# A change to a kernel

A Trainium2 kernel in Tile. Each change is traced through the code before it is run; then its result is given, and at the end why.

## The inputs

From the reference program:

~~~python
D_MODEL = 1024
BATCH = 1
SEQ = 256
DEPTH = 2
D_MIX = D_MODEL
HEAD_DIM = 64
A_HEADS = 4
A_WIDTH = A_HEADS * HEAD_DIM
A_CHUNK = 128
B_HEADS = 8
B_DK = 64
B_DV = 64
B_WIDTH = B_HEADS * B_DV
B_CONV = 4
B_CHUNK = 64
C_HEADS = 4
C_DK = 32
C_DV = 64
C_KEY = C_HEADS * C_DK
C_WIDTH = C_HEADS * C_DV
C_RANK = 16
C_TAU = 16.0
C_CHUNK = 64
D_FF = 2816
ALPHA = (2.0 * DEPTH) ** 0.25
BETA_INIT = (8.0 * DEPTH) ** -0.25
EPS = 1e-5
SPLITS = (A_WIDTH, A_WIDTH,
          3 * B_WIDTH, B_WIDTH, B_HEADS, B_HEADS,
          C_KEY, C_KEY, C_WIDTH, C_WIDTH, C_RANK)
D_IN = sum(SPLITS)
DEPTH_2 = 1
MIX_WIDTH = D_MODEL
A_WIDTH_2 = MIX_WIDTH // 2
B_WIDTH_2 = MIX_WIDTH - A_WIDTH_2
A_HEADS_2 = A_WIDTH_2 // HEAD_DIM
B_HEADS_2 = B_WIDTH_2 // (2 * HEAD_DIM)
DIL_PATTERNS = ((128, 1), (512, 4), (2048, 16))
BAND_BLOCK = 128
Q_BLOCK = 128
N_EXPERTS = 32
TOP_K = 4
D_FF_2 = D_MODEL
SWIGLU_LIMIT = 7.0
SWIGLU_ALPHA = 1.702
MOE_BLOCK = 128
RMS_EPS = 1e-6
def setup_inputs(seed=0):
    out = dict(first_inputs(seed))
    for name, value in second_inputs(seed + 1).items():
        if name != "x":
            out[name + "_2"] = value
    return out
def setup_inputs(seed=0):
    import zlib
    import numpy as np
    out = dict(_drawn_inputs(seed))
    spreads = {}
    factors = {'sgu_ln_g': 5.6,
     'sgu_ln_b': 8.0,
     'gla_gate_up': 2.705,
     'gla_gate_b': 5.015,
     'gla_norm_g': 2.787,
     'norm1_g_2': 3.433,
     'a_q_norm_g_2': 8.0,
     'a_k_norm_g_2': 8.0,
     'b_q_norm_g_2': 6.852,
     'b_k_norm_g_2': 6.672,
     'lambda_q1_2': 62.232,
     'lambda_k1_2': 200.0,
     'lambda_q2_2': 3.185,
     'diff_norm_g_2': 4.298,
     'b_router_2': 17.279,
     'b_gate_up_2': 38.856,
     'b_down_2': 48.944,
     'norm2_g_2': 2.814}
    for name, (base, spread) in spreads.items():
        noise = np.random.default_rng([zlib.crc32(name.encode()), seed]).standard_normal(out[name].shape)
        drawn = base * np.exp(spread * noise) if base else spread * noise
        out[name] = jnp.asarray(drawn.astype(out[name].dtype))
    for name, factor in factors.items():
        out[name] = (out[name] * factor).astype(out[name].dtype)
    return out
~~~

## The kernel

This version passes the check below. Parts that the changes do not touch are left out, as marked.

~~~python
import itertools
import math
from contextlib import ExitStack
import concourse.bass as bass
import concourse.tile as tile
from concourse import mybir
from concourse._compat import with_exitstack
F32 = mybir.dt.float32
F32R = mybir.dt.float32r
AF = mybir.ActivationFunctionType
OP = mybir.AluOpType
AX = mybir.AxisListType
PSUM = bass.MemoryType.PSUM
P = 128
D = 1024
KD = D // P
# ... lines 17 to 21 left out
def drain(steps):
    for _ in steps:
# ... lines 24 to 26 left out
class Kernel:
# ... lines 28 to 45 left out
    def n(self, s):
        self.uid += 1
        return f"{s}_{self.uid}"
# ... lines 49 to 52 left out
    def consts(self):
# ... lines 54 to 57 left out
        self.xT = self.xp.tile([P, KD, 2 * T], F32R, tag="xT", name="xT")
# ... lines 59 to 81 left out
        self.after = c.tile([P, P], F32, name="after")
        nc.vector.scalar_tensor_tensor(self.after, io, 0.0, self.same, op0=OP.is_lt, op1=OP.mult)
# ... lines 84 to 125 left out
    def up_block(self, w, ab, h, l):
        nc = self.nc
        for k in range(KD):
            nc.tensor.matmul(w[:, ab], h[:, k], self.xT[:, k], start=(k == 0), stop=False)
            nc.tensor.matmul(w[:, ab, :T], l[:, k], self.xT[:, k, :T], start=False, stop=(k == KD - 1))
    def conv_block(self, w, h, l):
        mm = self.nc.tensor.matmul
        for k in range(KD):
# ... lines 134 to 136 left out
            mm(w, l[:, k], xh, start=False, stop=(k == KD - 1))
    def up_block_t(self, w, ab, h, l, t):
        half = lambda x: x.rearrange("p (s i) -> p s i", s=2)[:, :, t * P : (t + 1) * P]
        for k in range(KD):
            self.nc.tensor.matmul(half(w[:, ab]), h[:, k], half(self.xT[:, k]), start=(k == 0), stop=False)
            self.nc.tensor.matmul(half(w[:, ab]), l[:, k], half(self.xT[:, k]), start=False, stop=(k == KD - 1))
    def split(self, v, low=None, pools=None):
# ... lines 144 to 147 left out
        nc.scalar.activation(h, v, AF.Copy)
# ... lines 149 to 156 left out
    def rstd(self, pool, var, eps, scale=1.0):
# ... lines 158 to 160 left out
        nc.vector.tensor_scalar(e, var, scale, eps, op0=OP.mult, op1=OP.add)
# ... lines 162 to 164 left out
    def rstd_wide(self, pool, var, eps, scale):
# ... lines 166 to 168 left out
        nc.vector.tensor_scalar(e, var, scale, eps, op0=OP.mult, op1=OP.add)
        nc.scalar.activation(r, e, AF.Ln)
        nc.scalar.activation(r, r, AF.Exp, scale=-0.5)
# ... lines 172 to 175 left out
    def to_T(self, src, t, ks=range(KD), psum=None):
        nc = self.nc
        ks = list(ks)
        for at in range(0, len(ks), 4):
# ... lines 180 to 187 left out
            nc.scalar.activation(h, v, AF.Copy)
            nc.vector.tensor_tensor(l, v, h.bitcast(F32), op=OP.subtract)
    def residual(self, acc, t, scale):
        for q in range(2):
            x = self.xn[t][:, q * 512 : (q + 1) * 512]
            self.nc.vector.scalar_tensor_tensor(acc[q], x, scale, acc[q], op0=OP.mult, op1=OP.add)
    def add_norm(self, pool, t, acc, eps, g, b, y):
        nc = self.nc
        st = pool.tile([P, 2, 6], F32, tag="ln_s", name=self.n("st"), bufs=2)
        for h in range(2):
            nc.vector.bn_stats(st[:, h], acc[h])
# ... lines 199 to 202 left out
        for h, s in enumerate(hs):
            nc.vector.scalar_tensor_tensor(y[:, s], acc[h], mv[:, 0:1], g[:, s], op0=OP.subtract, op1=OP.mult)
# ... lines 205 to 215 left out
    def ffn(self, w1, w3, w2, ln_g, ln_b, defer=2, extra=2, ahead=None, then=None, hook={}, after=None):
# ... lines 217 to 220 left out
        with self.tc.tile_pool(name=self.n("ffn"), bufs=2, reuse_waits="tile") as pool:
            acc = [[self.bank() for _ in range(2)] for _ in range(2)]
            def up(c):
                halves, hl = ahead if c == 0 else (self.up_pieces(w1, w3, c), None)
                gT = pool.tile([P, 2, 2 * T], F32R, tag="gT", name=self.n("gT"), bufs=3)
                for j in range(2):
# ... lines 227 to 235 left out
                    nc.scalar.activation(tmp, w[:, :, T:], AF.Copy)
# ... lines 237 to 242 left out
                    nc.scalar.activation(gT[:, j, :T], gf, AF.Copy)
                    nc.vector.tensor_tensor(gT[:, j, T:], gf, gT[:, j, :T].bitcast(F32), op=OP.subtract)
                return gT
            def products(gT, j, t, q, h, l, first, stop):
                gh = gT[:, j, t * P : (t + 1) * P]
                gl = gT[:, j, T + t * P : T + (t + 1) * P]
                mm = lambda g, w, start, stop: nc.tensor.matmul(acc[t][q], g, w[:, 0, q * 512 : (q + 1) * 512], start=start, stop=stop, skip_group_check=True)
# ... lines 250 to 252 left out
            def down(c, gT):
# ... lines 254 to 256 left out
                for j in range(2):
                    h, l = self.split(r[:, j : j + 1], pools=pools if c >= NCH - extra else None)
                    if late:
                        kept.append((gT, j, h, l))
                    for t in range(1 if late else 2):
                        for q in range(2):
                            products(gT, j, t, q, h, l, c == 0 and j == 0, (c in (0, NCH - 1)) and j == 1)
                        if c == 0 and j == 1:
                            self.residual(acc[t], t, 2.0 * ALPHA)
            def norm(t):
                self.add_norm(pool, t, acc[t], 4e-5, g_row, b_row, pool.tile([P, D], F32, tag="ln_y", name=self.n("y"), bufs=1))
            kept, prev = [], None
            for c in range(NCH):
# ... lines 270 to 273 left out
                hook.get(c, lambda: None)()
# ... lines 275 to 303 left out
    def natural(self, srcs, n, parts=None):
        w, hl = self.wide(), list(parts or ())
        def products(ks, t):
            for k in ks:
# ... lines 308 to 312 left out
                self.nc.tensor.matmul(w[:, t, :n], xl, h, start=False, stop=(k == KD - 1))
        if parts:
            for t in range(2):
                products(range(KD), t)
# ... lines 317 to 351 left out
    def mixing(self, l, ahead, after):
        nc, a, tc = self.nc, self.a, self.tc
        cols = lambda c0, c1: a["w_in"][l][:, c0:c1]
        with tc.tile_pool(name=self.n("mix"), bufs=1, reuse_waits="tile") as mp, tc.tile_pool(name=self.n("md"), bufs=1, space=bass.MemoryType.DRAM) as dp:
# ... lines 356 to 360 left out
            nc.scalar.activation(n1, w[:, :, :288], AF.Copy)
# ... lines 362 to 377 left out
            next(gla)
            zs = [mp.tile([P, 512], F32, name=f"zs{t}") for t in range(2)]
            sgu = self.sgu(cols)
            def gates():
# ... lines 382 to 385 left out
                yield
            acc = []
            def out(ks):
                acc.extend(self.wide() for _ in range(2))
                for k0 in ks:
                    for t in range(2):
                        self.to_T(self.mix[t], t, range(k0, k0 + 2))
                    yield from self.out_gemm(acc, a["w_out"][l], self.xT, (k0,), k0 == ks[0], False, ALPHA)
            fill = itertools.chain(gla, sgu, gates(), out((0, 6)))
            rest = lambda: next(fill, None)
# ... lines 396 to 406 left out
            def products(ks, t, qs):
                for k in ks:
                    xh, xl = (self.xT[:, k, at + t * P : at + (t + 1) * P] for at in (0, T))
                    for q in qs:
                        h, lo = (x[:, 0, q * 512 : (q + 1) * 512] for x in hl[k - 2])
                        for x, w, stop in ((xh, h, False), (xh, lo, False), (xl, h, k == 5)):
                            nc.tensor.matmul(acc[t][:, q], x, w, start=False, stop=stop, skip_group_check=True)
            def norm(t):
                self.add_norm(mp, t, [acc[t][:, 0], acc[t][:, 1]], 1e-5, g_row, b_row, self.b4("y"))
# ... lines 416 to 437 left out
    def out_gemm(self, acc, w, xT, ks, first, last, scale=None, gain=None):
        nc = self.nc
        for k0 in ks:
# ... lines 441 to 443 left out
            for j in range(2):
# ... lines 445 to 447 left out
                closed = start and scale is not None
                for t in range(2):
                    xh = xT[:, k, t * P : (t + 1) * P]
                    xl = xT[:, k, T + t * P : T + (t + 1) * P]
                    mm = lambda q, x, w, start, stop: nc.tensor.matmul(acc[t][:, q], x, w[:, 0, q * 512 : (q + 1) * 512], start=start, stop=stop, skip_group_check=True)
# ... lines 453 to 456 left out
                    if closed:
                        self.residual([acc[t][:, 0], acc[t][:, 1]], t, scale)
                self.beside()
                yield
# ... lines 461 to 463 left out
    def gate_out(self, o, gate, heads, dst):
# ... lines 465 to 471 left out
        r = self.rstd(self.mp, ss, 1e-5, scale=1.0 / 64)
        nc.vector.tensor_tensor(hv(dst), hv(sq), r[:, :, None].to_broadcast([P, heads, 64]), op=OP.mult)
    def sgu(self, cols):
# ... lines 475 to 478 left out
        for t in range(2):
# ... lines 480 to 489 left out
            uvs.append(uv)
        yield
        for t in range(2):
# ... lines 493 to 500 left out
            yield
    def gla_cols(self, cols):
# ... lines 503 to 507 left out
        for t in range(2):
            nc.scalar.activation(vr[t][:, :256], w[:, t, :256], AF.Copy)
        return vr
    def gla(self, n1, vr):
# ... lines 512 to 517 left out
        for t in range(2):
# ... lines 519 to 522 left out
            nc.scalar.activation(qkT[:, :, t], b[:, : 2 * P].rearrange("p (a i) -> p a i", a=2), AF.Copy)
            nc.scalar.activation(cgT[:, t], b[0:32, 2 * P : 3 * P], AF.Copy)
# ... lines 525 to 532 left out
        nc.scalar.activation(e, e, AF.Exp, scale=-1.0)
# ... lines 534 to 545 left out
        nc.scalar.activation(ki, b[:, 0:256], AF.Exp, scale=-1.0)
# ... lines 547 to 550 left out
        yield
# ... lines 552 to 564 left out
        yield
        S = [None] * 4
        for n in range(3):
            t, c = n // 2, n % 2
            r = slice(c * 64, c * 64 + 64)
            b = self.bank()
            nc.tensor.matmul(b[:, :256], kdec[r, t], vr[t][r, 0:256], start=True, stop=True)
            S[n + 1] = mp.tile([P, 256], F32, tag="gS", name=self.n("gS"), bufs=3)
            nc.vector.tensor_tensor(S[n + 1].rearrange("p (h i) -> p h i", h=4), b[:, :256].rearrange("p (h i) -> p h i", h=4),
                                    hd[:, :, None].to_broadcast([P, 4, 64]), op=OP.mult)
            if n:
                nc.vector.scalar_tensor_tensor(S[n + 1], S[n], eb[:, n * 64 + 63 : n * 64 + 64], S[n + 1], op0=OP.mult, op1=OP.add)
        yield
        for t in range(2):
            b = self.bank()
            for c in range(2):
                n = 2 * t + c
                r = slice(c * 64, c * 64 + 64)
                if n:
                    nc.tensor.matmul(b[r, :256], qd[:, n * 64 : n * 64 + 64], S[n], start=True, stop=False, skip_group_check=True)
                for h in range(4):
                    nc.tensor.matmul(b[r, h * 64 : h * 64 + 64], pT[r, t * 256 + h * 64 : t * 256 + h * 64 + 64], vr[t][r, h * 64 : h * 64 + 64],
                                     start=(n == 0 and h == 0), stop=True, skip_group_check=True)
            o = self.b2("go")[:, :256]
            nc.scalar.activation(o, b[:, :256], AF.Copy)
            self.gate_out(o, vr[t][:, 256:512], 4, self.mix[t][:, 768:1024])
            yield
    def conv(self, cols, b0, eng=None):
        nc, mp = self.nc, self.mp
        cw = lambda k, blk: self.pcol[:, k * 12 + blk : k * 12 + blk + 1]
        eng = eng or nc.vector
        o = self.b4("cv").rearrange("p (b i) -> p b i", b=4)
        for half in range(2):
            blk = b0 + 2 * half
            r = self.piece(cols(512 + blk * P, 512 + (blk + 2) * P).rearrange("(k p) f -> p k f", p=P))
            w = self.wide()
            for j in range(2):
                self.conv_block(w[:, 0, j * T : (j + 1) * T], *self.split(r[:, :, j * P : (j + 1) * P]))
            self.beside()
            pre = self.b2("pre").rearrange("p (b i) -> p b i", b=2)
            nc.scalar.activation(pre, w[:, 0].rearrange("p (b i) -> p b i", b=2), AF.Copy)
            cv = self.b2("cv").rearrange("p (b i) -> p b i", b=2)
            for j in range(2):
                eng.tensor_scalar(cv[:, j], pre[:, j], cw(3, blk + j), None, op0=OP.mult)
                for i in range(3):
                    eng.scalar_tensor_tensor(cv[:, j, 3 - i :], pre[:, j, : T - 3 + i], cw(i, blk + j), cv[:, j, 3 - i :], op0=OP.mult, op1=OP.add)
            nc.scalar.activation(o[:, 2 * half : 2 * half + 2], cv, AF.Silu)
        return o
    def unit(self, x, bias):
        nc = self.nc
        sq = self.b4("sq").rearrange("p (b i) -> p b i", b=4)
        nc.scalar.activation(sq, x, AF.Square)
        rs = self.b4("rs").rearrange("p (b i) -> p b i", b=4)
        for q in range(2):
            b = self.bank()
            for j in range(2):
                nc.tensor.matmul(b[:, j * T : (j + 1) * T], self.same, sq[:, 2 * q + j], start=True, stop=True)
            nc.scalar.activation(rs[:, 2 * q : 2 * q + 2], b.rearrange("p (b i) -> p b i", b=2), AF.Ln, bias=self.e6)
        nc.scalar.activation(rs, rs, AF.Exp, scale=-0.5, bias=bias)
        out = []
        for t in range(2):
            out.append(self.held("KQ", "KQ", 4).rearrange("p (b i) -> p b i", b=4))
            ts = slice(t * P, (t + 1) * P)
            nc.vector.tensor_tensor(out[t], x[:, :, ts], rs[:, :, ts], op=OP.mult)
        return out
    def ada_start(self):
        nc, a, sp = self.nc, self.a, self.modp
        ct = sp.tile([P, P], F32, name="ct")
        nc.gpsimd.memset(ct, 0.0)
        nc.gpsimd.dma_start(ct[0:8, :], a["c_2"].rearrange("o (k p) -> (o k) p", p=P))
        yield
        b = self.wide()[:, 0]
        nc.tensor.transpose(b[:, :P], ct, self.ident)
        sc = sp.tile([P, 8], F32, name="sc")
        nc.scalar.activation(sc, b[:, :8], AF.Silu)
        self.sc, self.mod = sc, []
    def ada(self, r, pool):
        nc, a, sp = self.nc, self.a, self.modp
        if r == 0:
            yield from self.ada_start()
        m = sp.tile([P, 512], F32, name=f"mod{r}")
        br = sp.tile([P, 512], F32, tag="modt", name=f"bada{r}")
# ... lines 647 to 663 stand in the diff
        nc.vector.tensor_tensor(m, w, br, op=OP.add)
        self.mod.append(m)
        yield
    def gain_rows(self, A, name, scratch):
        self.row_into(scratch, self.a[name])
        yield
        self.nc.vector.scalar_tensor_tensor(A, A, 1.0, scratch, op0=OP.add, op1=OP.mult)
        yield
    def mod_out(self):
        self.mods = self.ctx.enter_context(self.tc.tile_pool(name="mods", bufs=1, space=bass.MemoryType.DRAM)).tile([3, 4, 512], F32, name="mods")
        for r, m in enumerate(self.mod):
            for j in range(4):
                self.nc.gpsimd.dma_start(self.mods[r, j : j + 1], m[32 * j : 32 * j + 1, :])
    def mod_row(self, r, ix):
        src = self.mods[ix // 2, 2 * (ix % 2) : 2 * (ix % 2) + 2].rearrange("a f -> (a f)")
        self.nc.gpsimd.dma_start(r, bass.AP(tensor=src.tensor, offset=src.offset, ap=[[0, P], [1, D]]))
        return r
    def second_consts(self, sp):
        nc = self.nc
        I32 = mybir.dt.int32
        self.biasA = sp.tile([P, 8, 384], F32, name="biasA")
        self.biasB = sp.tile([P, 4, 384], F32, name="biasB")
        di, mi = (self.biasB[:, i].bitcast(I32) for i in range(2))
        tmp = self.raw.tile([P, 2048], F32, tag="raw", name=self.n("raw"))
        d, cnt, mf, neg, ln = (tmp[:, i * 384 : (i + 1) * 384] for i in range(5))
        nc.gpsimd.iota(di[:, 0:128], pattern=[[-1, 128]], base=0, channel_multiplier=1)
        nc.gpsimd.iota(di[:, 128:384], pattern=[[-1, 256]], base=128, channel_multiplier=1)
        nc.vector.tensor_copy(d, di)
        nc.vector.tensor_scalar(cnt, d, 128.0, None, op0=OP.is_le)
        for m in (3, 15):
            nc.vector.tensor_scalar(mi, di, m, None, op0=OP.bitwise_and)
            nc.vector.tensor_copy(mf, mi)
            nc.vector.scalar_tensor_tensor(cnt, mf, 0.0, cnt, op0=OP.is_equal, op1=OP.add)
        nc.vector.tensor_scalar(neg, d, 0.0, -1e30, op0=OP.is_lt, op1=OP.mult)
        nc.vector.tensor_scalar(ln, cnt, 1.0, -1e30, op0=OP.is_lt, op1=OP.mult)
        nc.vector.tensor_tensor(ln, ln, neg, op=OP.add)
        for at, val in ((2.0, math.log(2.0)), (3.0, math.log(1.5))):
            nc.vector.tensor_scalar(mf, cnt, at, val, op0=OP.is_ge, op1=OP.mult)
            nc.vector.tensor_tensor(ln, ln, mf, op=OP.add)
        for h in range(8):
            nc.vector.scalar_tensor_tensor(self.biasA[:, h], d, -(2.0 ** -(h + 1)), ln, op0=OP.mult, op1=OP.add)
        for h in range(4):
            nc.vector.scalar_tensor_tensor(self.biasB[:, h], d, -(2.0 ** (-2 * (h + 1))), neg, op0=OP.mult, op1=OP.add)
    def mod_norm(self, t, src, A, B, h, sq, psum=None):
        nc = self.nc
        ss = self.sp.tile([P, 1], F32, tag="mn_s", name=self.n("mn_s"), bufs=2)
        nc.scalar.activation(sq, src, AF.Square, accum_out=ss)
        r = self.rstd(self.sp, ss, 1e-6, scale=1.0 / D)
        hs = [slice(q * 512, (q + 1) * 512) for q in range(2)]
        for s in hs:
            nc.vector.tensor_tensor(h[:, s], src[:, s], A[:, s], op=OP.mult)
        for s in hs:
            nc.vector.scalar_tensor_tensor(h[:, s], h[:, s], r, B[:, s], op0=OP.mult, op1=OP.add)
        self.to_T(h, t, psum=psum)
    def attention_loads(self, ap):
        nc, a = self.nc, self.a
        gt = ap.tile([P, P], F32, name="gt")
        nc.gpsimd.memset(gt, 0.0)
        for i, name in enumerate(("a_q_norm_g_2", "a_k_norm_g_2", "b_q_norm_g_2", "b_k_norm_g_2")):
            for c in range(2):
                nc.gpsimd.dma_start(gt[i : i + 1, c * 64 : c * 64 + 64], a[name])
        lq = ap.tile([P, 4, 64], F32, name="lq")
        for i, name in enumerate(("lambda_q1_2", "lambda_k1_2", "lambda_q2_2", "lambda_k2_2")):
            self.row_into(lq[:, i], a[name][0])
        dg = self.rows(ap, a["diff_norm_g_2"][0], 128, "dg")
        self.att_par = gt, lq, dg
    def route_loads(self, pool, scratch):
        nc, a = self.nc, self.a
        wr = scratch.tile([P, KD, 32], F32, name="wr")
        nc.gpsimd.dma_start(wr, a["w_router_2"][0].rearrange("(k p) e -> p k e", p=P))
        br = self.rows(pool, a["b_router_2"][0], 32, "br")
        w = pool.tile([P, KD, 2, 32], F32R, name="wrs")
        nc.scalar.activation(w[:, :, 0], wr, AF.Copy)
        nc.vector.tensor_tensor(w[:, :, 1], wr, w[:, :, 0].bitcast(F32), op=OP.subtract)
        self.route_par = br, w.rearrange("p k s e -> p k (s e)")
    def attention(self, after_norm, rb, ob, NE, N2, ahead):
        nc, a = self.nc, self.a
        with self.tc.tile_pool(name="att", bufs=1, reuse_waits="tile") as ap:
            gt, lq, dg = self.att_par
            xT2 = ap.tile([P, KD, 2 * T], F32R, name="xT2")
# ... lines 744 to 746 left out
            self.beside = lambda: stages.pop(0)() if stages else None
            self.rows2 = after_norm()
            gain2 = self.gain_rows(self.rows2[0], "norm2_g_2", rb.tile([P, D], F32, tag="sq", name="gain2"))
            next(gain2)
# ... lines 751 to 753 left out
            next(gain2)
# ... lines 755 to 767 left out
            def qk(i, w, col):
# ... lines 769 to 776 left out
                def turn():
                    for t in range(2):
# ... lines 779 to 781 left out
                        nc.scalar.activation(out[:, :, t * P : (t + 1) * P], b.rearrange("p (a i) -> p a i", a=4), AF.Copy, scale=gcol[:, col : col + 1])
                return out, turn
            def values(i, v):
                w = self.natural([cols(i)], 512)
                for t in range(2):
                    nc.scalar.activation(v[t], w[:, t], AF.Copy)
# ... lines 788 to 803 left out
            def transposed(s):
# ... lines 805 to 808 left out
                nc.scalar.activation(eT, b[:, :384], AF.Copy)
# ... lines 810 to 817 left out
            def a_values(p):
# ... lines 819 to 826 left out
                nc.scalar.activation(hi, o[:, :T], AF.Copy)
# ... lines 828 to 851 left out
            def b_turn(t):
# ... lines 853 to 857 left out
                nc.scalar.activation(hi, v, AF.Copy)
                nc.vector.tensor_tensor(xT2[:, 4:8, T + t * P : T + (t + 1) * P], v, hi.bitcast(F32), op=OP.subtract)
            def at(*steps):
                stages.append(lambda: [f(*x) for f, *x in steps])
# ... lines 862 to 881 left out
            acc = [self.wide() for _ in range(2)]
            at((a_scores, 1)), at((a_values, 0)), at((a_scores, 2)), at((a_values, 1), (a_scores, 3))
            at((a_values, 2)), at((a_values, 3))
            drain(self.out_gemm(acc, a["w_out_2"][0], xT2, (4, 6, 0), True, False, 1.0, g1))
            r = self.scaled(self.piece(a["w_out_2"][0][2 * P : 4 * P, :].rearrange("(k p) f -> p k f", p=P)), g1)
            hl = [self.split(r[:, j : j + 1]) for j in range(2)]
            for t in range(2):
                for q in range(2):
                    for k in (2, 3):
                        xh, xl = (xT2[:, k, o + t * P : o + (t + 1) * P] for o in (0, T))
                        h, lo = (x[:, 0, q * 512 : (q + 1) * 512] for x in hl[k - 2])
                        for x, w, stop in ((xh, h, False), (xh, lo, False), (xl, h, k == 3)):
                            nc.tensor.matmul(acc[t][:, q], x, w, start=False, stop=stop, skip_group_check=True)
        return acc
# ... lines 896 to 899 left out
        self.before = c.tile([P, P], F32, name="before")
        nc.vector.tensor_tensor(self.before, self.causal, self.ident, op=OP.subtract)
# ... lines 902 to 905 left out
    def route(self, mp, acc, rb, N2):
# ... lines 907 to 911 left out
        self.xT = mp.tile([P, KD, 2 * T], F32R, name="xT3")
# ... lines 913 to 916 left out
        for t in range(2):
            src = acc[t].rearrange("p a b -> p (a b)")
            self.mod_norm(t, src, *rows, h2[t], rb.tile([P, D], F32, tag="sq", name=self.n("sq")))
            for k in range(KD):
                for i, at in enumerate((0, T)):
                    x = self.xT[:, k, at + t * P : at + (t + 1) * P]
                    nc.tensor.matmul(w[:, t].rearrange("p s e -> p (s e)"), x, wr[:, k], start=(k + i == 0), stop=(k + i == KD))
            nc.scalar.activation(self.hH[:, t], h2[t], AF.Copy)
            nc.gpsimd.tensor_tensor(self.hL[:, t], h2[t], self.hH[:, t].bitcast(F32), op=OP.subtract)
            nc.scalar.activation(self.xn[t], src, AF.Copy)
# ... lines 927 to 970 left out
    def moe_order(self):
        gu, dn = self.a["w_gate_up_2"][0], self.a["w_down_2"][0]
        for e in range(33):
            if e < 32:
                yield from (gu[e][k * P : (k + 1) * P, :].rearrange("(o p) f -> p o f", p=P) for k in range(KD))
            if e:
                yield from (dn[e - 1][q * 256 : (q + 1) * 256, :].rearrange("(k p) f -> p k f", p=P) for q in range(4))
    def moe_slots(self, ne, n2):
        while True:
            for _ in range(ne):
                yield self.rawE.tile([P, 2048], F32, tag="rawE", name=self.n("rawm"))
            x = self.xp.tile([P, 2, 2048], F32, tag="xT", name=self.n("rawm"))
            for i in range(2):
                yield x[:, i]
            for _ in range(4):
                yield self.raw.tile([P, 2048], F32, tag="raw", name=self.n("rawm"))
            for _ in range(n2):
                yield self.raw2.tile([P, 2048], F32, tag="raw2", name=self.n("rawm"))
    def prefetch(self, n, queue=None):
        for _ in range(n):
            src, r = next(self.order), next(self.slots)
            v = r.rearrange("p (k f) -> p k f", k=src.shape[1])
            (queue or self.nc.sync).dma_start(v, src)
            self.ready.append(v)
    def moe_piece(self, src):
# ... lines 996 to 1002 left out
        return self.ready.pop(0)
    def gather(self, place, n):
        nc, mo = self.nc, self.mo2
        XT = mo.tile([P, KD, 4 * 64], F32, tag="XT", name=self.n("XT"), bufs=2)[:, :, : n * 64]
# ... lines 1007 to 1009 left out
        for k0 in range(0, KD, 4):
# ... lines 1011 to 1019 left out
            nc.scalar.activation(XT[:, k0 : k0 + 4], wv, AF.Copy)
        return XT, oh
    def gated(self, oh, gate, n):
        G = []
        for t in range(2):
# ... lines 1025 to 1027 left out
            G.append(g)
        return G
    def gate_up(self, src, sel, XT):
        nc, mo = self.nc, self.mo2
        gu = self.wide()
        for k in range(KD):
# ... lines 1034 to 1047 left out
        nc.scalar.activation(s, g, AF.Sigmoid, scale=1.702)
# ... lines 1049 to 1051 left out
    def down(self, src, sel, act, G, acc, first, last):
# ... lines 1053 to 1057 left out
        nc.scalar.activation(aT, td[:, 0].rearrange("p (s c i) -> p s c i", s=4, c=2), AF.Copy)
# ... lines 1059 to 1073 left out
        nc.scalar.activation(GT, tg[:, 0, :T], AF.Copy)
        for t in range(2):
            for c in range(2):
                r = slice(c * 64, c * 64 + 64)
                nc.tensor.matmul(acc[t][c], GT[r, t * P : (t + 1) * P], y[r, :], start=first, stop=first or last, skip_group_check=True)
        if first:
            for t in range(2):
                self.residual(acc[t], t, 1.0)
    def overflow(self, acc):
        nc, tc, a, mo = self.nc, self.tc, self.a, self.mo2
        most = nc.values_load(self.cnt[0:1, 32:33], min_val=0, max_val=T)
        with tc.If(most > 64):
            with tc.For_i(0, 32, 1) as e:
                have = nc.values_load(self.cnt[0:1, bass.ds(e, 1)], min_val=0, max_val=T)
                def part(r):
                    sel = mo.tile([P, 64], F32, tag="osel", name=self.n("osel"))
                    nc.vector.tensor_copy(sel, self.eye32[:, bass.ds(e, 1)].to_broadcast([P, 64]))
                    pl = mo.tile([P, 2, 1], F32, tag="opl", name=self.n("opl"))
                    gt = mo.tile([P, 2, 1], F32, tag="ogt", name=self.n("ogt"))
                    for t in range(2):
                        nc.vector.tensor_scalar(pl[:, t], self.place[:, t, bass.ds(e, 1)], -64.0 * r, None, op0=OP.add)
                        nc.vector.tensor_copy(gt[:, t], self.gate[:, t, bass.ds(e, 1)])
                    XT, oh = self.gather([pl[:, t] for t in range(2)], 1)
                    G = self.gated(oh, [gt[:, t] for t in range(2)], 1)
                    gu = lambda k: a["w_gate_up_2"][0][bass.ds(e, 1), k * P : (k + 1) * P, :].rearrange("o p f -> p o f")
                    dn = lambda q: a["w_down_2"][0][bass.ds(e, 1), q * 256 : (q + 1) * 256, :].rearrange("o (k p) f -> p (o k) f", p=P)
                    self.down(dn, sel, self.gate_up(gu, sel, XT), [g[:, 0] for g in G], acc, False, True)
                with tc.If(have > 64):
                    part(1)
                with tc.If(have > 128):
                    part(2)
                    part(3)
    def moe_loads(self):
        nc, a = self.nc, self.a
        self.bgu = self.mo.tile([P, 512], F32, name="bgu")
        for j in range(4):
            nc.sync.dma_start(self.bgu[32 * j : 32 * j + 32], a["b_gate_up_2"][0][:, j * 512 : (j + 1) * 512])
        self.bd = self.mo.tile([32, D], F32, name="bd")
        nc.sync.dma_start(self.bd, a["b_down_2"][0])
        self.g2 = self.mo.tile([P, 512], F32, name="g2")
        for c in range(2):
            g = self.mods[2, 2 + c]
            nc.sync.dma_start(self.g2[c * 64 : c * 64 + 64], bass.AP(tensor=g.tensor, offset=g.offset, ap=[[0, 64], [1, 512]]))
    def moe(self):
        nc, a = self.nc, self.a
        sets, prev = {}, None
        listed = lambda i: None
        sel = lambda e: self.eye32[:, e : e + 1].to_broadcast([P, 64])
        for e in range(33):
            if e < 32:
                if e % 4 == 0:
                    of = lambda x: [x[:, t, e : e + 4] for t in range(2)]
                    XT, oh = self.gather(of(self.place), 4)
                    if e == 0:
                        self.gates()
                    sets[e // 4] = XT, self.gated(oh, of(self.gate), 4)
                XT = sets[e // 4][0][:, :, (e % 4) * 64 : (e % 4) * 64 + 64]
                act = self.gate_up(listed, sel(e), XT)
            if e == 1:
                acc = [[self.bank() for _ in range(2)] for _ in range(2)]
            if e:
                G = [g[:, (e - 1) % 4] for g in sets[(e - 1) // 4][1]]
                self.down(listed, sel(e - 1), prev, G, acc, e == 1, e == 32)
            prev = act
        self.overflow(acc)
        for t in range(2):
            o = self.rawE.tile([P, 2048], F32, tag="rawE", name=self.n("out"))
            for c in range(2):
                cs = slice(c * 512, (c + 1) * 512)
                if c:
                    nc.scalar.activation(o[:, cs], acc[t][c], AF.Copy)
                else:
                    nc.vector.tensor_copy(o[:, cs], acc[t][c])
                nc.sync.dma_start(self.out[0, t * P : (t + 1) * P, cs], o[:, cs])
    def run(self):
        tc, nc, a, ctx_E, NE, N2 = self.tc, self.nc, self.a, self.ctx, 2, 8
        self.moe_consts()
        self.load_x()
        ffn = lambda l, i, ln, **k: self.ffn(a[f"ffn{i}_w1"][l], a[f"ffn{i}_w3"][l], a[f"ffn{i}_w2"][l], a[f"ln{ln}_g"][l], a[f"ln{ln}_b"][l], ahead=self.ahead, **k)
        to_ffn = lambda l, i: lambda: self.up_ahead(a[f"ffn{i}_w1"][l], a[f"ffn{i}_w3"][l])
        columns = lambda srcs, n: lambda: [x for q in range(2) for x in self.natural_parts(srcs, n, q)]
# ... lines 1155 to 1161 stand in the diff
                w = a["w_in"][l]
                with_ada(2 * l, ffn, l, 1, 1, loads=lambda: self.mixing_loads(l, pool), after=columns([w[:, 2560:2832], w[:, 3344:3360]], 288))
                self.mixing(l, self.ahead, to_ffn(l, 2))
            if l == 0:
                with_ada(1, ffn, l, 2, 3, after=to_ffn(1, 1))
        self.mod_out()
        self.early.close()
        self.rawE = ctx_E.enter_context(tc.tile_pool(name="rawE", bufs=NE, side="right", reuse_waits="tile"))
        rb = self.dense.enter_context(tc.tile_pool(name="rowp", bufs=1, side="right", reuse_waits="tile"))
        rows = lambda *ixs: [self.mod_row(rb.tile([P, D], F32, tag=f"row{i}", name=f"row{ix}"), ix) for i, ix in enumerate(ixs)]
        rows1 = rows(1, 0)
        h = [rb.tile([P, D], F32, tag=f"h{t}", name=f"h{t}") for t in range(2)]
        scratch = lambda: rb.tile([P, D], F32, tag="sq", name=self.n("sq"))
        with tc.tile_pool(name="bias", bufs=1, side="right", reuse_waits="tile") as bp:
            self.route_loads(rb, bp)
            self.attention_loads(bp)
            gain1 = self.gain_rows(rows1[0], "norm1_g_2", scratch())
            next(gain1)
            ffn(1, 2, 3, defer=2, extra=1, after=columns([a["w_in_2"][0][:, 1536:2048]], 512), then=lambda t: self.mod_norm(t, self.xn[t], *rows1, h[t], scratch()),
                hook={3: lambda: self.second_consts(bp), 5: lambda: next(gain1)})
            acc = self.attention(lambda: rows(4, 3), rb, h, NE, N2, self.ahead)
        self.splits.close()
        with tc.tile_pool(name="mo", bufs=1) as self.mo:
            self.moe_loads()
            with tc.tile_pool(name="raw2", bufs=N2, reuse_waits="tile") as self.raw2:
                with tc.tile_pool(name="route", bufs=1, reuse_waits="tile") as rt:
                    self.route(rt, acc, rb, N2)
                self.dense.close()
                with tc.tile_pool(name="mo2", bufs=1, side="right", reuse_waits="tile") as self.mo2:
                    self.moe()
class Gdn:
    def __init__(self, kernel):
        self.k, self.nc, self.mp, self.dp = kernel, kernel.nc, kernel.mp, kernel.dp
        self.b2, self.b4, self.bank, self.held = kernel.b2, kernel.b4, kernel.bank, kernel.held
    def gates(self, n1, dtb, nega):
        nc, mp, k = self.nc, self.mp, self.k
        xg = mp.tile([P, 2, 16], F32, name="xg")
        nc.vector.tensor_copy(xg[:, :, 0:8], n1[:, :, 0:8])
        nc.vector.tensor_tensor(xg[:, :, 8:16], n1[:, :, 8:16], bc(dtb[:, None, :], [P, 2, 8]), op=OP.add)
        e = mp.tile([P, 2, 16], F32, name="xg_e")
        nc.scalar.activation(e, xg, AF.Abs)
        nc.scalar.activation(e, e, AF.Exp, scale=-1.0)
        nc.scalar.activation(e, e, AF.Ln, bias=1.0)
        lb = mp.tile([P, 2, 8], F32, name="lb")
        nc.vector.scalar_tensor_tensor(lb, xg[:, :, 0:8], 0.0, e[:, :, 0:8], op0=OP.min, op1=OP.subtract)
        beta = mp.tile([P, 2, 8], F32, name="beta")
        nc.scalar.activation(beta, lb, AF.Exp)
        lg = mp.tile([P, 2, 8], F32, name="lg")
        nc.vector.scalar_tensor_tensor(lg, xg[:, :, 8:16], 0.0, e[:, :, 8:16], op0=OP.max, op1=OP.add)
        nc.vector.tensor_tensor(lg, lg, bc(nega[:, None, :], [P, 2, 8]), op=OP.mult)
        b = self.bank()
        bv = b[:, :64].rearrange("p (t c h) -> p t c h", t=2, c=4)
        for t in range(2):
            for c, lhs in enumerate((k.incl, k.after, k.half[:, 0], k.half[:, 1])):
                nc.tensor.matmul(bv[:, t, c], lhs, lg[:, t], start=True, stop=True)
        ea = self.ea = mp.tile([P, 2, 4, 8], F32, name="ea")
        nc.scalar.activation(ea, bv, AF.Exp)
        self.kdf = mp.tile([P, 2, 8], F32, name="kdf")
        nc.vector.tensor_tensor(self.kdf, ea[:, :, 1], beta, op=OP.mult)
        self.Fs, self.Fi = [], []
        for t in range(2):
            R = self.b2("R")
            nc.gpsimd.tensor_tensor(v8(R), bc(k.mi[:, None, :], [P, 8, 64]), bc(lg[:, t, :, None], [P, 8, 64]), op=OP.mult)
            b = self.bank()
            nc.tensor.matmul(b, k.after, R, start=True, stop=True)
            d = v8(self.b2("dec"))
            nc.scalar.activation(d, v8(b), AF.Exp)
            nc.gpsimd.tensor_tensor(d, d, bc(beta[:, t, :, None], [P, 8, 64]), op=OP.mult)
            self.Fs.append(v8(self.held("F", "Fs", 4)))
            self.Fi.append(v8(self.held("F", "Fi", 4)))
            nc.gpsimd.tensor_tensor(self.Fs[t], d, bc(k.ms[:, None, :], [P, 8, 64]), op=OP.mult)
            nc.gpsimd.tensor_tensor(self.Fi[t], d, bc(k.mi[:, None, :], [P, 8, 64]), op=OP.mult)
    def pairs(self, A, B, t, out):
        banks = [self.bank()[:, :256].rearrange("p (a i) -> p a i", a=4) for _ in range(2)]
        for p in range(4):
            for c in range(2):
                for h in range(2):
                    r, cs = slice(h * 64, h * 64 + 64), slice(c * 64, c * 64 + 64)
                    self.nc.tensor.matmul(banks[h][cs, p], A[t][r, p, cs], B[t][r, p, cs], start=True, stop=True)
        for h in range(2):
# ... lines 1242 to 1295 left out
    def natural(self, vT):
        nc, k, ea = self.nc, self.k, self.ea
        self.X, self.kd = [], []
        for t in range(2):
# ... lines 1300 to 1303 left out
            nc.scalar.activation(X[:, :, 0:64], v8(b), AF.Copy)
# ... lines 1305 to 1309 left out
            self.X.append(X)
            self.kd.append(kd)
# ... lines 1312 to 1316 left out
    def solve(self, rest):
        nc, X = self.nc, self.X
        NT, z = [], []
        for t in range(2):
# ... lines 1321 to 1324 left out
            NT.append(v8(self.b4("NT")))
# ... lines 1326 to 1328 left out
            nc.scalar.activation(NT[t][64:128, :, 64:128], v8(b)[64:128], AF.Copy)
            rest()
        for t in range(2):
            z.append(v8(self.b4("z")))
# ... lines 1333 to 1343 left out
        for t in range(2):
# ... lines 1345 to 1348 left out
            self.Ut.append(self.held("KQ", "Ut", 4))
            nc.scalar.activation(self.Ut[t], b, AF.Copy)
# ... lines 1351 to 1354 left out
            self.WT.append(self.held("F", "WT", 4).rearrange("p (a i) -> p a i", a=4))
            nc.scalar.activation(self.WT[t], b.rearrange("p (a i) -> p a i", a=4), AF.Copy)
# ... lines 1357 to 1411 left out
def kernel(**inputs):
# ... lines 1413 to 1424 left out
    for i, (shape, dtype) in enumerate(_OUTS):
        dt = _mybir.dt.from_np(_np.dtype(dtype))
        outs.append(nc.dram_tensor(f"out_{i}_dram", shape, dt, kind="ExternalOutput").ap())
# ... lines 1428 to 1432 left out
~~~

## The check

Each version is built for the chip and then run in the instruction-level simulator with its race detector on. The run must end, and the outputs must be finite and agree with the reference within bounds. A version can fail by a data race, a semaphore race, a deadlock, NaN or inf, wrong values, a read of memory that it has not written, or a refusal by the build. The simulator fills memory that was never written with NaN and refuses most reads of bytes that still belong to an earlier tile. Tile gives a tile its slot at its first write; tiles of one tag take their slots in the order in which the code first writes them, while other ready work may be reordered; a deadlock over slots is found when the kernel is built. The race detector takes semaphore waits and drains, with what follows from them, as order. Queue order serves between TensorE's matmuls and transposes, except in the row-tile case below; on another engine it does not order a compute instruction's write after an earlier compute instruction's read, whatever the distance. It also counts as data races, when nothing orders them, two engines on one PSUM bank and 32-partition quadrant, reads included; two matmuls from different row tiles of one tiling mode into one bank and quadrant; and two Pool instructions in which different Q7 cores both read or both write the same 16 partitions, the cores being counted from each operand's start partition. A wait on an engine's compute instruction covers its earlier compute instructions. Most reads of SBUF or PSUM bytes last written under another tensor's name are refused, padding included.

## Change 1, to the kernel above

~~~diff
--- before.py
+++ after.py
@@ -647,17 +647,24 @@
         src = a["b_ada_2"]
         nc.gpsimd.dma_start(br, bass.AP(tensor=src.tensor, offset=src.offset + r * 2048, ap=[[512, 4], [0, 32], [1, 512]]))
         acc = pool.tile([P, 4, 512], F32, tag="ada", name=self.n("ada"))
-        for k in range(KD):
+        def load(k):
             for hf in range(2):
-                v = pool.tile([P, 2, 512], F32, tag="adaw", name=self.n("adaw"), bufs=3)
+                v = pool.tile([P, 2, 512], F32, tag="adaw", name=self.n("adaw"), bufs=4)
                 c0 = r * 2048 + hf * 1024
                 nc.sync.dma_start(v, a["w_ada_2"][0][k * P : (k + 1) * P, c0 : c0 + 1024].rearrange("p (j f) -> p j f", j=2))
-                o = acc[:, 2 * hf : 2 * hf + 2]
-                nc.gpsimd.tensor_scalar(v if k else o, v, self.sc[:, k : k + 1], None, op0=OP.mult)
+                pieces.append(v)
+        pieces = []
+        load(0)
+        yield
+        for k in range(KD):
+            if k < KD - 1:
+                load(k + 1)
+            for hf in range(2):
+                v, o = pieces.pop(0), acc[:, 2 * hf : 2 * hf + 2]
+                nc.scalar.activation(v if k else o, v, AF.Copy, scale=self.sc[:, k : k + 1])
                 if k:
                     nc.gpsimd.tensor_tensor(o, o, v, op=OP.add)
-            if k:
-                yield
+            yield
         w = self.wide()[:, 0]
         for j in range(4):
             nc.tensor.matmul(w[32 * j : 32 * j + 32, :], self.ones[:, :32], acc[:, j], start=True, stop=True, tile_position=(0, 32 * j))
@@ -1155,7 +1162,7 @@
         def with_ada(r, f, *x, loads=lambda: None, **k):
             with tc.tile_pool(name=self.n("ada"), bufs=1, reuse_waits="tile") as pool:
                 steps = self.ada(r, pool)
-                f(*x, hook={1: loads, **{c: lambda: next(steps, None) for c in range(2, 12)}}, **k)
+                f(*x, hook={1: loads, **{c: lambda: next(steps, None) for c in range(2, 13)}}, **k)
         self.ahead = None
         for l in range(2):
             with tc.tile_pool(name=self.n("par"), bufs=1) as pool:
~~~

### Trace

1. The diff, hunk by hunk.
   - Hunk 1a: `load(k)` issues two sync-queue DMAs of [128, 2, 512] F32 into tag `adaw`. Its `bufs` goes from 3 to 4, at 4096 bytes per partition per slot. The tiles are queued in the list `pieces`.
   - Hunk 1b: `load(0)` is followed by a new bare `yield`. The k loop then loads k + 1 ahead of using k.
   - Hunk 1c: the multiply moves from `nc.gpsimd.tensor_scalar` to `nc.scalar.activation(..., AF.Copy, scale=self.sc[:, k : k + 1])`. The add into `acc` stays on GpSimd.
   - Hunk 1d: `if k: yield` becomes an unconditional `yield`.
   - Hunk 2: the hook keys change from `range(2, 12)` to `range(2, 13)`.

2. Operands of the moved multiply. The source `v` and the destination (`v` or a view of `acc`) are SBUF F32, and the scale is a [128, 1] F32 column. The Trainium skill's page on ScalarE activation LUTs allows scale as a per-partition pointer operand, and `qk` in this kernel has the form `AF.Copy, scale=gcol[:, col : col + 1]`. The in-place form `v` to `v` uses one pattern for both input and output. The operand question closes as legal.

3. Who writes `self.sc`? `ada_start` does, with `nc.scalar.activation(sc, b[:, :8], AF.Silu)`, after its only `yield`. For r = 0 that line runs at the second `next`. The first Copy that reads `sc` runs at the third. For r = 1 and 2 it was written in the earlier block. `sp` is `self.modp`, which outlives the `ada` pool, so the read is in order.

4. Slots of `adaw`, first trips. `load(0)` takes slots 0 and 1. At k = 0, `load(1)` takes slots 2 and 3, and the two Copies then read slots 0 and 1 into `acc`, which frees them. At k = 1, `load(2)` needs slots 0 and 1; their last readers are those Copies, already in program order. The two pieces of k = 1 are scaled in place and added by GpSimd, freeing 2 and 3.
   Middle trip, k = 4: `load(5)` takes the pair last used by k = 3, whose adds are earlier in the code. Last trip, k = 7: no load, and `pieces` holds exactly two tiles. At most four are live, and no load waits on work written after it. No slot cycle appears.

5. Ordering of the new engine pair. ScalarE writes `v` or `acc`, and GpSimd then reads both. Tile tracks these as read-after-write across engines and generates the semaphores. The overwrite of a freed slot by a DMA depends on the release, which covers the accessors. Neither operation touches PSUM, so GpSimd's lack of a PSUM port does not matter. No race is visible here.

6. Names. `pieces` is assigned after the `def load` that uses it, but before `load(0)` runs, so the closure resolves. `c0` and `v` inside `load` are local. `src` still names the bias AP and is not reused by `load`. Space grows by 4096 bytes per partition; the total cannot be formed from the printed lines.

7. Count the generator's steps. Old, r = 0: one yield in `ada_start`, seven yields for k = 1 to 7, and one after `self.mod.append(m)`. The append therefore runs in the ninth `next`. Old, r = 1 or 2: seven yields, with the append in the eighth.
   New, r = 0: call 1 stops in `ada_start`, call 2 after `load(0)`, call 3 after k = 0, call 10 after k = 7, and call 11 does the matmuls, the bias add and the append. New, r = 1 or 2: call 1 is `load(0)`, calls 2 to 9 are k = 0 to 7, and call 10 appends.

8. How many calls are made? The hook keys run from 2 to 12, which is 11 calls if each key is reached. The caller is `for c in range(NCH):` with `hook.get(c, lambda: None)()`. The definition of `NCH` is left out, so its value must come from shapes. In `down`, each chunk uses `r[:, j : j + 1]` for j in 0, 1 as row blocks of w2, each 128 rows, since `products` contracts over 128 partitions. One chunk covers 256 of `D_FF = 2816`, and 2816 / 256 = 11. `gT` agrees, with two blocks per chunk. So c runs from 0 to 10.

9. Keys 2 to 10 give 9 calls. That met the old need exactly for r = 0 (9) and left one spare for the others (8). Key 11 was already beyond the loop, and the new key 12 is too. Widening the range adds no call from the printed loop. The new needs are 11 and 10.

10. Is something else draining the generator? `with_ada` is printed: it makes `steps`, calls `f` and leaves the pool. It has no `drain(steps)`, and `steps` is local, so only hook entries can advance it. The rest of `ffn` is left out. No printed line there calls a hook after the loop, and a late call would have to be keyed 11 and 12. The printed lines do not close this suspicion.

11. Follow the result. For r = 0 the ninth call finishes k = 6, with `load(7)` issued and never used. For r = 1 and 2 the ninth call finishes k = 7 without reaching `w = self.wide()[:, 0]`. The append is reached in none of the three. `self.mod` exists as `[]`, set at the end of `ada_start`, so no Python name error occurs.

12. `mod_out` creates the DRAM tile `mods` [3, 4, 512] and loops over `enumerate(self.mod)`, which is empty. No DMA writes `mods`. The next reader is `rows(1, 0)`, whose `mod_row` issues `nc.gpsimd.dma_start(r, bass.AP(tensor=src.tensor, ...))` from `self.mods[0, ...]`. `moe_loads` reads `self.mods[2, 2 + c]` later.
    The bytes behind `mods` have no writer in any schedule. Were the read let through, NaN would enter `rows1` and then `mod_norm`. The build might also object, since Tile gives a tile its slot at its first write and this one has none. The plainest description is a read of memory never written.

13. Weighing. The engine move, the fourth buffer and the prefetch order show no fault in what is printed. The step count does: two additional yields against an unchanged eleven-trip loop leave all three modulation rows unproduced, independent of schedule. The first failure is expected at the read of `mods` in `mod_row`. NaN downstream or a refusal by the build are the neighbouring ways this could be reported. The remaining doubt is whether left-out lines of `ffn` call keys 11 and 12. The forecast is failure by a read of unwritten memory.

Verdict before the run: it reads memory that it has not written, or goes out of bounds (chance of passing: 10 in 100).

### Result

The version produced NaN or inf.

~~~text
NonfiniteError: mods_8724 has 131072 nan elements, 100%
~~~

## Trying a fix

Steps 7 to 12 found this. The 131072 NaN elements are 128 × 1024, the broadcast that `mod_row` reads from the unwritten `mods`. The append must fit nine calls for r = 0; merging the end steps of the k loop saves two and keeps the prefetch.

~~~diff
--- before.py
+++ after.py
@@ -665,5 +665,6 @@
                 if k:
                     nc.gpsimd.tensor_tensor(o, o, v, op=OP.add)
-            yield
+            if 0 < k < KD - 1:
+                yield
         w = self.wide()[:, 0]
         for j in range(4):
~~~

Yields before the append become 1 + 1 + 6 for r = 0 and 1 + 6 otherwise, so it runs in calls nine and eight, as before the change. At most four `adaw` pieces stay live, and each load follows its slot's last reader in code order. The fourth buffer's 4096 bytes per partition are already in change 1, and the `mod` tiles are now written. The earlier build went through, which favours a pass. Chance of passing: 88 in 100.

The patched version passed the check.

The run confirms that the patch cures the fault within the printed caller; it was not run on a chip. The trace inferred the nine calls, since the line of `NCH` is left out; the pass shows that at least nine are made. The patch gives up two step boundaries: k = 0 shares a step with k = 1, and k = 7 with the closing matmuls. By the trace's count, keys 11 and 12 remain dead and could go.

## Why change 1 failed

The rule comes from the code: a generator that hooks advance, with no drain behind it, must get as many calls as its yields before the last side effect, and one more. The old spacing of the yields protected the original, with no call to spare for r = 0. A chip would be harmed too, since the modulation rows are never computed or stored; its values there are not run.

The trace in hindsight. Steps 7 to 12 decided it, and their count recomputes correctly. Place and cause match the message, but step 13's "failure by a read of unwritten memory" names the result otherwise than the run did: the message reports NaN, in `mods` itself and not downstream in `rows1`. Step 13 had named NaN as a neighbouring report.

Step 8 inferred 11 chunks because the `NCH` line is left out, and step 10 left open whether unseen lines of `ffn` call keys 11 and 12. The pass of the patched version, whose r = 0 needs nine, excludes fewer than nine calls. The run showed no second fault.

To carry over. When a change adds yields to a generator that a loop's hooks advance, or takes away such calls, and nothing drains it afterwards, count the calls needed up to its final side effect and compare them with the hook keys the loop actually reaches, since widening the key range past the last trip adds none.
